# A change to a kernel

A Trainium2 kernel in raw Bass. Each change is traced through the code before it is run; then its result is given, and at the end why.

## The inputs

From the reference program:

~~~python
D_MODEL = 1024
BATCH = 1
SEQ = 1024
DEPTH = 2
DEC_BATCH = 8
DEC_SEQ = 16
PAST_LEN = 256
CHUNK = 64
HEAD_DIM = 64
D_MIX = D_MODEL
D_CONV = D_MIX // 4
CONV_WIDTH = 3
D_ATTN = D_MIX // 2
ATTN_HEADS = D_ATTN // HEAD_DIM
KV_HEADS = 2
GQA_GROUP = ATTN_HEADS // KV_HEADS
D_KV = KV_HEADS * HEAD_DIM
WINDOW = 128
WIN_CHUNKS = WINDOW // CHUNK
ROPE_DIM = HEAD_DIM // 4
ROPE_THETA = 500000.0
D_GMLP = D_MIX // 4
GMLP_HEADS = D_GMLP // HEAD_DIM
GMLP_CHUNK = 128
D_FF = 4 * D_MODEL
D_IN_PROJ = 3 * D_CONV + D_ATTN + 2 * D_KV + 2 * D_GMLP
EPS = 1e-6
kernel_name = "hymba_style_streaming_conv_swa_gmlp"
_drawn_inputs = setup_inputs
def setup_inputs(seed: int = 0) -> dict:
    key = jax.random.key(seed)
    ks = jax.random.split(key, 20)
    f32 = jnp.float32
    def nrm(k, shape, s):
        return jax.random.normal(k, shape, f32) * s
    w_buf = min(WINDOW, PAST_LEN)
    return {
        "x_prompt": nrm(ks[0], (BATCH, SEQ, D_MODEL), 1.0),
        "x_sample": nrm(ks[1], (DEC_BATCH, DEC_SEQ, D_MODEL), 1.0),
        "cache_conv": nrm(ks[2], (DEPTH, DEC_BATCH, CONV_WIDTH - 1, D_CONV), 1.0),
        "cache_k": nrm(ks[3], (DEPTH, DEC_BATCH, w_buf, KV_HEADS, HEAD_DIM), 1.0),
        "cache_v": nrm(ks[4], (DEPTH, DEC_BATCH, w_buf, KV_HEADS, HEAD_DIM), 1.0),
        "w_norm1": 1.0 + nrm(ks[5], (DEPTH, D_MODEL), 0.02),
        "w_in": nrm(ks[6], (DEPTH, D_MODEL, D_IN_PROJ), D_MODEL ** -0.5),
        "w_conv": nrm(ks[7], (DEPTH, CONV_WIDTH, D_CONV), CONV_WIDTH ** -0.5),
        "attn_sinks": nrm(ks[8], (DEPTH, ATTN_HEADS), 1.0),
        "gmlp_ln_g": 1.0 + nrm(ks[9], (DEPTH, D_GMLP), 0.02),
        "gmlp_ln_b": nrm(ks[10], (DEPTH, D_GMLP), 0.02),
        "w_spatial": nrm(ks[11], (DEPTH, GMLP_HEADS, GMLP_CHUNK, GMLP_CHUNK), GMLP_CHUNK ** -0.5),
        "b_spatial": 1.0 + nrm(ks[12], (DEPTH, GMLP_HEADS, GMLP_CHUNK), 0.1),
        "w_group_norm": 1.0 + nrm(ks[13], (DEPTH, D_MIX), 0.02),
        "w_out": nrm(ks[14], (DEPTH, D_MIX, D_MODEL), D_MIX ** -0.5),
        "w_norm2": 1.0 + nrm(ks[15], (DEPTH, D_MODEL), 0.02),
        "w_ff1": nrm(ks[16], (DEPTH, D_MODEL, D_FF), D_MODEL ** -0.5),
        "w_ff2": nrm(ks[17], (DEPTH, D_FF, D_MODEL), D_FF ** -0.5),
        "w_norm_final": 1.0 + nrm(ks[18], (D_MODEL,), 0.02),
    }
def setup_inputs(seed=0):
    import zlib
    import numpy as np
    out = dict(_drawn_inputs(seed))
    spreads = {}
    factors = {'attn_sinks': 6.944,
     'gmlp_ln_g': 21.339,
     'gmlp_ln_b': 20.396,
     'w_group_norm': 2.885,
     'w_norm2': 2.678,
     'w_norm_final': 24.488}
    for name, (base, spread) in spreads.items():
        noise = np.random.default_rng([zlib.crc32(name.encode()), seed]).standard_normal(out[name].shape)
        drawn = base * np.exp(spread * noise) if base else spread * noise
        out[name] = __import__('jax').numpy.asarray(drawn.astype(out[name].dtype))
    for name, factor in factors.items():
        out[name] = (out[name] * factor).astype(out[name].dtype)
    return out
~~~

## The kernel

This version passes the check below. Parts that the changes do not touch are left out, as marked.

~~~python
from contextlib import ExitStack
import numpy as np
import concourse.bass as bass
from concourse import mybir
F32 = mybir.dt.float32
F32R = mybir.dt.float32r
ALU = mybir.AluOpType
ACT = mybir.ActivationFunctionType
AX_X = mybir.AxisListType.X
P = 128
D = 1024
SEQ = 1024
# ... lines 13 to 16 left out
CHUNK = 64
# ... lines 18 to 24 left out
T = (SEQ + DEC_BATCH * DEC_SEQ) // P
TS = T - 1
ROWS = T * P
KD = D // P
GROUPS = 3
# ... lines 30 to 32 left out
KEYS_S = CHUNK + DEC_SEQ
LEAD = 3
MASKED = -3.0e38
COL_CONV, COL_Q, COL_KV, COL_U, COL_END = 0, 768, 1280, 1536, 2048
LAG = (1, 4)
U_KVG, U_U, U_CONV, U_Q, U_OUT, U_FF, U_END = 0, 8, 12, 24, 32, 48, 60
# ... lines 39 to 71 left out
    def tick(self, key=None):
        if self.now["l"] == 0:
            self.n += self.by
            self.seen[key] = self.n
        return self.sem, self.by
    def at(self, key):
        n = self.plan.get(key, self.by)
        return self.sem, self.now["l"] * self.plan.get("total", self.by) + n + self.base
# ... lines 80 to 88 left out
def program(nc, io, plan):
# ... lines 90 to 93 left out
    with ExitStack() as ctx:
# ... lines 95 to 111 left out
        h_all = place("h_all", [P, 2, KD, ROWS], F32R)
# ... lines 113 to 129 left out
        S = place("S", [P, 2, HEADS * P], at=base_n)
# ... lines 131 to 140 left out
        base_h = base_u - 2 * KD * ROWS * 4
        ring_all = place("ring_all", [P, 2, KD, ROWS], F32R, at=base_h)
        b_all = place("b_all", [P, 2, KD, ROWS], at=base_h)
        z_all = place("z_all", [P, 2, KD, ROWS], F32R, at=base_h)
# ... lines 145 to 156 left out
        y_rows = [b_all[:, h, k:k + 2, 0:512] for h in range(2) for k in range(0, KD, 2)]
# ... lines 158 to 165 left out
        part = [place(f"part{p}", [P, 512], at=base_u + 2048 * p) for p in range(HALF)]
# ... lines 167 to 183 left out
        gcT = place("gcT", [P, KD])
# ... lines 185 to 206 left out
        ps = ctx.enter_context(nc.psum_tensor("ps", [P, 8, 512], F32))
# ... lines 208 to 213 left out
        def sig(name, by=1, primed=None):
            return Signal(nc, ctx, name, plan, now, by, primed)
# ... lines 216 to 243 left out
        last_landed = plain("last_landed")
        op_hi, op_lo = plain("op_hi"), plain("op_lo")
        z_hi_done, z_lo_done, z_used = plain("z_hi_done"), plain("z_lo_done"), plain("z_used")
        part_set = plain("part_set")
        t_made = plain("t_made")
        pair_done, x_added, e_added = plain("pair_done"), plain("x_added"), plain("e_added")
        layer_in = sig("layer_in", 16)
        g1_in = sig("g1_in", 16)
        g2_in = sig("g2_in", 16)
        mid_in = sig("mid_in", 16)
        diag_in = sig("diag_in", 16)
        vs_in = sig("vs_in", 16)
        conv_sent = sig("conv_sent", 16)
        outs = sig("outs", 16)
        norm_ss, norm_ms, norm_r, xn_ready = sig("norm_ss"), sig("norm_ms"), sig("norm_r"), sig("xn_ready", primed=primed)
        norm_T, norm_hi, norm_lo = sig("norm_T", primed=primed), sig("norm_hi"), sig("norm_lo")
        conv_full, a_done, z_done, yc_done = sig("conv_full"), sig("a_done"), sig("z_done"), sig("yc_done")
        cc_T, cc_done, zst_T, zst_out = sig("cc_T"), sig("cc_done"), sig("zst_T"), sig("zst_out")
        gate_in = sig("gate_in", 16)
        kvg_full, kn_raw, v_done = sig("kvg_full"), sig("kn_raw"), sig("v_done")
        k_rot, kT_full, kT_done = sig("k_rot"), sig("kT_full"), sig("kT_done")
        prep_T, ws_done, kc_done, ws_zero = sig("prep_T"), sig("ws_done"), sig("kc_done"), sig("ws_zero")
        vg_done, mv_done, ve_done, rln_done = sig("vg_done"), sig("mv_done"), sig("ve_done"), sig("rln_done")
        vn_ready, mixed_full, mixed_out = sig("vn_ready"), sig("mixed_full"), sig("mixed_out")
        u_full, u_raw, ygT_done = sig("u_full"), sig("u_raw"), sig("ygT_done")
        q_full, qn_raw, q_rot, qT_full, qT_done = (sig("q_full"), sig("qn_raw"), sig("q_rot"), sig("qT_full"),
                                                   sig("qT_done"))
        sc_full, mx_done, exp_done, p_ready = sig("sc_full"), sig("mx_done"), sig("exp_done"), sig("p_ready")
        pT_full, pT_done, vmix_set = sig("pT_full"), sig("pT_done"), sig("vmix_set")
        pv_full, yat_done, sq_done, sq_sum = sig("pv_full"), sig("yat_done"), sig("sq_done"), sig("sq_sum")
        mix_hi, mix_lo = sig("mix_hi"), sig("mix_lo", primed=primed)
        ssm_full, sg_done, rg_done = sig("ssm_full"), sig("sg_done"), sig("rg_done")
        out_full, out_acc = sig("out_full"), sig("out_acc")
        dve_step = plain("dve_step")
        next_ss, next_ms, next_r = plain("next_ss"), plain("next_ms"), plain("next_r")
        fin_in, fin_y = plain("fin_in"), plain("fin_y")
        fin_out = plain("fin_out")
        block = ctx.enter_context(nc.Block())
        def tile(t):
            return slice(t * P, (t + 1) * P)
        def sides_of(n, t):
            return [(n, t, 0), (n, t, 2)]
        def attn_of(n, t):
            return [(n, t, 1)]
        def out_table():
            order = [key for t in range(7) for key in sides_of(0, t)] + attn_of(0, 0) + sides_of(0, 7)
            order += attn_of(0, 1) + sides_of(0, TS) + [key for t in range(2, T) for key in attn_of(0, t)]
            order += [key for t in range(LEAD) for key in sides_of(1, t)]
            for t in range(T):
                order += attn_of(1, t) + (sides_of(1, t + LEAD) if t + LEAD < T else [])
            banks = [0, 2] * 3 + [3, 4, 0, 2] * T
            banks = banks[:3 * T] + [1, 0, 2, 3] * T
            table, last = {}, {}
            for key, bank in zip(order, banks):
# ... lines 298 to 369 left out
        def gain_of(i):
            if not U_OUT <= i < U_OUT + 16:
                return None
            part, j = (i - U_OUT) // 4 % 2, (i - U_OUT) % 4
            k = 2 + j if part else (0, 1, 6, 7)[j]
# ... lines 375 to 382 left out
        def _(sp):
# ... lines 384 to 409 left out
            def cols_unit(n, shift, ks, k0, c0):
                s = n % RAW
                dst = raw[:, s, :].rearrange("p (k e) -> p k e", k=4)
                unit(n, shift, dst, ks[bass.ds(k0, 4), :, bass.ds(c0, P)].rearrange("k p e -> p k e"))
            def w1_units(n, shift, f0):
                for c in range(2):
                    for hk in range(2):
                        cols_unit(n + 2 * c + hk, shift, ff1_k, now["l"] * KD + 4 * hk, f0 + c * P)
            def store_ops(b, ks):
                for k in ks:
# ... lines 420 to 425 left out
            def store_raw(b):
                parts = row_parts(b)
                sp.wait_ge(q_done, now["l"] * CHUNKS + 2 * b + 2)
                for k, name in enumerate(ROW_RAW):
                    sp.dma_start(ff_raw[now["l"], k, b], parts[name]).then_inc(raw_sent[b % 2], 16)
# ... lines 431 to 458 left out
            def f_units(b):
# ... lines 460 to 463 left out
                for j in range(4):
                    c, hk = divmod(j, 2)
                    k0, c0 = now["l"] * KD + 4 * hk, (2 * b + c) * P
# ... lines 467 to 472 left out
            def bring_x(part):
                tiles = (slice(0, HALF), slice(HALF, T))[part]
                sp.dma_start(x[:, tiles, :], x_kept[now["l"], tiles].rearrange("t p d -> p t d")).then_inc(
                    x_back[part], 16)
# ... lines 477 to 480 left out
            for l in range(DEPTH):
                now["l"] = l
                for k in range(KD):
# ... lines 484 to 504 left out
                for c in range(2):
                    for hk in range(2):
                        cols_unit(U_U + 2 * c + hk, 0, in_k, l * KD + 4 * hk, COL_U + c * P)
                for cb in range(6):
                    if cb == 0:
# ... lines 510 to 512 left out
                        for b in range(DEC_BATCH):
                            load(kc[64 * (b % 2):64 * (b % 2) + 64, b // 2, :],
                                 cache_k[l, b, CHUNK:2 * CHUNK].rearrange("r h d -> r (h d)"), mid_in, "last")
                    col = COL_CONV + (cb % 3) * 256 + (cb // 3) * P
                    for hk in range(2):
                        cols_unit(U_CONV + 2 * cb + hk, 0, in_k, l * KD + 4 * hk, col)
                for k in range(KD):
                    rows_unit(U_Q + k, 0, in_rows, l * D + k * P, COL_Q, 512)
                sp.wait_ge(*mixed_full.at(TS))
                sp.nop(nofuse=True)
                load(vs[0:64], cache_v[l, :, CHUNK:2 * CHUNK].rearrange("b r h d -> r b (h d)"),
# ... lines 524 to 526 left out
                for n in range(2):
                    for part in range(2):
                        for j in range(4):
                            i = U_OUT + 8 * n + 4 * part + j
                            cols = slice(n * 512, n * 512 + 512)
                            s = i % RAW
                            if part == 1:
# ... lines 534 to 604 left out
            for k, t in enumerate(final_order(DEPTH)):
# ... lines 606 to 704 left out
        def _(act):
# ... lines 706 to 743 left out
            def norm_high(w, t):
                for h, bank in enumerate(norm_banks(w, t)):
# ... lines 746 to 782 left out
            def rows_high(b, ks):
                l = now["l"]
                parts = row_parts(b)
                for k in ks:
# ... lines 787 to 790 left out
                    nc.scalar.activation(row_op[:, o % 3, 0, :], parts[name], ACT.Copy).then_inc(row_hi, 1)
# ... lines 792 to 811 left out
            def z_high(grp, js):
                act.wait_ge(b_in["b12"], 16 * (now["l"] * FGROUPS + grp + 1))
                act.wait_ge(z_used, 2 * (now["l"] * FGROUPS + grp) + js[0] // 2)
                for j in js:
                    nc.scalar.activation(zh[j % 2], b12[:, j, :].rearrange("p (a n) -> p a n", a=KD),
# ... lines 817 to 854 left out
            def copy_part(n, p):
# ... lines 856 to 863 left out
                nc.scalar.activation(part[p][:], ps[:, pair_bank(n, p), :], ACT.Copy).then_inc(part_set, 1)
# ... lines 865 to 900 left out
            for l in range(DEPTH):
# ... lines 902 to 940 left out
                nc.scalar.activation(kcT[:], ps[:, 3, :], ACT.Copy).then_inc(*kc_done.tick())
                def conv_a(c):
# ... lines 943 to 945 left out
                    for g in range(GROUPS):
                        act.wait_ge(*(conv_full.at((3 * c, g)) if g < GROUPS - 1 else released(U_CONV + 6 * c + 1)))
                        if c == 1:
                            act.wait_ge(*yc_done.at((0, GROUPS - 1)))
# ... lines 950 to 961 left out
                split(range(U_Q, U_Q + 2))
                conv_a(1)
                split(range(U_Q + 2, U_Q + 6))
                conv_state(1)
                split(range(U_Q + 6, U_Q + 8))
                def copy_q(t):
                    act.wait_ge(*(q_full.at(t) if t < TS else released(U_Q + 7)))
# ... lines 969 to 973 left out
                def copy_qT(t):
                    act.wait_ge(*qT_full.at(t))
                    if t >= 1:
                        act.wait_ge(*sc_full.at(t - 1))
                    src = ps[:, 2, :]
                    if t < TS:
                        nc.scalar.activation(qT[:], src, ACT.Copy).then_inc(*qT_done.tick(t))
                    else:
                        sv = src.rearrange("p (h b q) -> p b h q", h=G4, b=DEC_BATCH)
                        dv = qT[:].rearrange("p (b h q) -> p b h q", b=DEC_BATCH, h=G4)
                        nc.scalar.activation(dv, sv, ACT.Copy).then_inc(*qT_done.tick(t))
# ... lines 985 to 995 left out
                def mixed_high(t):
                    act.wait_ge(*pv_full.at(t))
                    if t >= 1:
                        act.wait_ge(*mix_lo.at(t - 1))
                        act.wait_ge(*sq_done.at(t - 1))
                    nc.scalar.activation(yat[:], ps[:, 7, :].rearrange("p (h n) -> p h n", h=G4),
                                         ACT.Copy).then_inc(*yat_done.tick(t))
                    nc.scalar.activation(hTh[:, 0:2, tile(t)], yc[:, :, tile(t)], ACT.Copy)
                    act.wait_ge(*yat_done.at(t))
                    nc.scalar.activation(hTh[:, 2:6, tile(t)], yat[:], ACT.Copy)
                    nc.scalar.activation(hTh[:, 6:8, tile(t)], ygT[:, :, tile(t)], ACT.Copy).then_inc(*mix_hi.tick(t))
                def squares_of(t):
                    if t >= 1:
                        act.wait_ge(*ssm_full.at(t - 1))
                    nc.scalar.activation(sq6[:, 0:2, :], yc[:, :, tile(t)], ACT.Square)
                    nc.scalar.activation(sqg[:], ygT[:, :, tile(t)], ACT.Square)
                    nc.scalar.activation(sq6[:, 2:6, :], yat[:], ACT.Square).then_inc(*sq_done.tick(t))
                def turned_back(t):
                    act.wait_ge(*pT_full.at(t))
                    if t >= 1:
                        act.wait_ge(*pv_full.at(t - 1))
                    n = P if t < TS else KEYS_S
                    nc.scalar.activation(pT[0:n, 0:512], ps[0:n, 5, :], ACT.Copy)
                    nc.scalar.activation(pT[0:n, 512:1024], ps[0:n, 6, :], ACT.Copy).then_inc(*pT_done.tick(t))
                for i in range(T):
                    if i == TS:
                        split(range(U_OUT, U_OUT + 2))
# ... lines 1023 to 1036 stand in the diff
                        turned_back(i - 2)
                split(range(U_OUT + 4, U_OUT + 8))
                exponentials(TS)
                for t in (TS - 2, TS - 1):
                    mixed_high(t)
                    squares_of(t)
                    turned_back(t + 1)
                mixed_high(TS)
                squares_of(TS)
                split(range(U_OUT + 8, U_OUT + 16))
                for t in range(T + 2):
                    if t >= 2:
                        norm_high(2, t - 2)
                    if t < T:
                        norm_sum(t)
                    if t in (TS - 2, TS - 1):
                        split([U_FF + t - TS + 2])
                    if t in (TS, T):
                        split([U_FF + t - TS + 2])
                split(range(ids_of_w1(1), ids_of_w1(1) + 4))
                relu_sq(0)
                for which in (0, 1):
                    for pair in range(2):
                        s_high(which, pair)
# ... lines 1061 to 1143 left out
        def _(dve):
            steps = [0]
            def link(ins):
                steps[0] += 1
                ins.then_inc(dve_step, 1)
                dve.wait_ge(dve_step, steps[0])
# ... lines 1150 to 1170 left out
            def norm_low(w, t):
                for h, bank in enumerate(norm_banks(w, t)):
# ... lines 1173 to 1177 left out
            def rotate(src, heads, t, done):
# ... lines 1179 to 1184 left out
                link(V.tensor_tensor(rtB[:, 0:heads, 8:16], v[:, :, 0:8], s1, ALU.mult))
# ... lines 1186 to 1206 left out
                        last = V.tensor_tensor(zs[:, :, 2:], bank[:, n:GW].rearrange("p (b q) -> p b q", b=DEC_BATCH),
                                               aT[:, SEQ:].rearrange("p (b q) -> p b q", b=DEC_BATCH), ALU.mult)
                    last.then_inc(*z_done.tick((c, g)))
            def conv_taps(c):
                dve.wait_ge(*z_done.at((c, GROUPS - 1)))
                dve.wait_ge(*layer_in.at("last"))
                for zv, yv in ((lambda j: zT[:, j:j + SEQ], aT[:, 0:SEQ]),
                               (lambda j: zs[:, :, j:j + DEC_SEQ],
                                aT[:, SEQ:].rearrange("p (b q) -> p b q", b=DEC_BATCH))):
                    link(V.tensor_scalar(yv, zv(0), wcT[:, c, 0:1], None, ALU.mult))
                    for j in (1, 2):
                        link(V.scalar_tensor_tensor(yv, zv(j), wcT[:, c, j:j + 1], yv, ALU.mult, ALU.add))
            def conv_gate(c):
                for g in range(GROUPS):
                    cb = 3 * c + 2
                    dve.wait_ge(*(conv_full.at((cb, g)) if g < GROUPS - 1 else released(U_CONV + 2 * cb + 1)))
                    V.tensor_tensor(yc[:, c, g * GW:(g + 1) * GW], ps[:, (0, 4)[cb % 2] + g, 0:GW],
                                    aT[:, g * GW:(g + 1) * GW], ALU.mult).then_inc(*yc_done.tick((c, g)))
            def scores_view(t):
                w = P if t < TS else KEYS_S
                return ps[:, 3:5, 0:4 * w].rearrange("p b (h n) -> p b h n", h=4), w
            def s_view(t, w):
                return S[:, t % 2, 0:8 * w].rearrange("p (b h n) -> p b h n", b=2, h=4)
            def by_head(v, w):
# ... lines 1231 to 1239 stand in the diff
                V.tensor_scalar(nmx[:], mx[:], -SC, None, ALU.mult)
                V.tensor_tensor(sd[:], sink[:, kind, :], mx[:], ALU.subtract).then_inc(*mx_done.tick(t))
            def softmax_norm(t):
                w = P if t < TS else KEYS_S
                dve.wait_ge(*exp_done.at(t))
                link(V.tensor_tensor(den[:], den[:], es[:], ALU.add))
                link(V.reciprocal(den[:], den[:]))
                V.tensor_tensor(s_view(t, w), s_view(t, w), by_head(den[:], w), ALU.mult).then_inc(*p_ready.tick(t))
            def value_rows(t):
                if t >= 1:
                    dve.wait_ge(*pv_full.at(t - 1))
                if t < TS:
                    V.tensor_copy(vmix[0:64, :], v_sb[0:64, t, :])
                    if t == 0:
                        ins = V.memset(vmix[64:128, :], 0.0)
                    else:
                        ins = V.tensor_copy(vmix[64:128, :], v_sb[64:128, t - 1, :])
                    ins.then_inc(*vmix_set.tick(t))
            def mixed_low(t):
                dve.wait_ge(*mix_hi.at(t))
                for k0, k1, src in ((0, 2, yc[:, :, tile(t)]), (2, 6, yat[:]),
                                    (6, 8, ygT[:, :, tile(t)])):
                    last = V.tensor_tensor(hTl[:, k0:k1, tile(t)], src, hTh[:, k0:k1, tile(t)].bitcast(F32),
                                           ALU.subtract)
                last.then_inc(*mix_lo.tick(t))
            def square_sums(t):
# ... lines 1266 to 1268 left out
                link(V.tensor_tensor(sq6[:, 2:4, :], sq6[:, 2:4, :], sq6[:, 4:6, :], ALU.add))
# ... lines 1270 to 1282 left out
            def add_sides(n, t):
                add_rows(n, t, 0)
                add_rows(n, t, 2)
# ... lines 1286 to 1316 left out
            def rows_low(b, ks):
                parts = row_parts(b)
                for k in ks:
                    o = row_number(b, k)
                    dve.wait_ge(row_hi, row_count(b, k))
                    V.tensor_tensor(row_op[:, o % 3, 1, :], parts[ROW_OPS[k]], row_op[:, o % 3, 0, :].bitcast(F32),
# ... lines 1323 to 1358 left out
            def s_make(which, pair):
                def rows(half, depth, part):
                    k = 4 * depth + 2 * pair
                    return h_all[:, part, k:k + 2, half * HR:(half + 1) * HR].bitcast(F32)
                out = s_full[which][:, 2 * pair:2 * pair + 2, :]
                if which == 0:
                    link(V.tensor_tensor(out, rows(1, 0, 0), rows(1, 1, 0), ALU.add))
                    link(V.tensor_tensor(out, out, rows(1, 0, 1), ALU.add))
                    ins = V.tensor_tensor(out, out, rows(1, 1, 1), ALU.add)
                elif which == 1:
# ... lines 1369 to 1371 left out
                    link(V.tensor_tensor(out, first, rows(0, 0, 0), ALU.subtract))
                    ins = V.tensor_tensor(out, out, rows(0, 0, 1), ALU.subtract)
                elif which == 2:
                    link(V.tensor_tensor(out, rows(0, 0, 0), rows(1, 0, 0), ALU.subtract))
                    link(V.tensor_tensor(out, out, rows(0, 0, 1), ALU.add))
                    ins = V.tensor_tensor(out, out, rows(1, 0, 1), ALU.subtract)
                else:
# ... lines 1379 to 1381 left out
                    link(V.tensor_tensor(out, rows(0, 1, 0), second[:, 0], ALU.subtract))
                    link(V.tensor_tensor(out, out, second[:, 1], ALU.subtract))
# ... lines 1384 to 1451 left out
            def z_low(grp, j):
                dve.wait_ge(z_hi_done, (now["l"] * FGROUPS + grp) * HALF + j + 1)
                V.tensor_tensor(zl[j % 2], b12[:, j, :].rearrange("p (a n) -> p a n", a=KD), zh[j % 2].bitcast(F32),
                                ALU.subtract).then_inc(z_lo_done, 1)
            def add_pair(n, p):
# ... lines 1457 to 1466 left out
                if kind == "P1":
                    dve.wait_ge(part_set, (now["l"] * FGROUPS + grp) * HALF + p + 1)
                    ins = V.tensor_tensor(left, part[p][:], left, ALU.add)
# ... lines 1470 to 1474 left out
                elif kind == "P6":
                    link(V.tensor_tensor(part[p][:], bank, part[p][:], ALU.add))
                    ins = V.tensor_tensor(right, part[p][:], right, ALU.add)
                elif kind == "P3":
                    ins = V.tensor_tensor(right, bank, right, ALU.add)
                elif kind == "P7":
                    link(V.tensor_tensor(part[p][:], bank, part[p][:], ALU.add))
                    rows = x[:, HALF + p, :].rearrange("p (n d) -> p n d", n=2)
                    ins = V.tensor_tensor(rows, part[p][:].unsqueeze(1).broadcast_to([P, 2, 512]), rows, ALU.add)
# ... lines 1484 to 1495 left out
            for l in range(DEPTH):
                now["l"] = l
                def gate_moments(t):
                    dve.wait_ge(*vg_done.at(t))
                    link(V.bn_stats(bst[:], vn[:, t % 3, :]))
# ... lines 1501 to 1503 left out
                def gate_norm(t):
# ... lines 1505 to 1508 left out
                    link(V.scalar_tensor_tensor(row, row, mv[:, t % 2, 0:1], lng[:], ALU.subtract, ALU.mult))
# ... lines 1510 to 1561 left out
                        rotate(kn[:, i % 2, :], 2, i, k_rot)
                        gate_moments(i)
                split(range(U_CONV, U_CONV + 4))
                gate_norm(TS)
                mix_out(TS - 2)
                u_gate(0, 0)
                mix_out(TS - 1)
                u_gate(0, 1)
                mix_out(TS)
                u_gate(0, 2)
                split(range(U_CONV + 4, U_CONV + 6))
                for g in range(GROUPS):
                    u_gate(1, g)
                split(range(U_CONV + 6, U_CONV + 8))
                conv_z(0)
                split(range(U_CONV + 8, U_CONV + 10))
                conv_taps(0)
                split(range(U_CONV + 10, U_CONV + 12))
                conv_gate(0)
                split(range(U_Q, U_Q + 4))
                conv_z(1)
                split(range(U_Q + 4, U_Q + 6))
                conv_taps(1)
                conv_gate(1)
                split(range(U_Q + 6, U_Q + 8))
                V.tensor_scalar(sink[:, 1, :], ones[:], sink1[:, 0:1], 8.0, ALU.mult, ALU.mult)
                link(V.tensor_scalar(sink[:, 0, :], sink[:, 0, :], 8.0, None, ALU.mult))
                def group_scale(t):
                    dve.wait_ge(*ssm_full.at(t))
                    V.tensor_scalar(sg[:, t, 0:1], ps[:, 1, 0:1], 1.0 / 256, EPS, ALU.mult, ALU.add)
                    V.tensor_scalar(sg[:, t, 1:2], ps[:, 1, 1:2], 1.0 / 512, EPS, ALU.mult, ALU.add)
                    V.tensor_scalar(sg[:, t, 2:3], ps[:, 1, 2:3], 1.0 / 256, EPS, ALU.mult,
                                    ALU.add).then_inc(*sg_done.tick(t))
# ... lines 1595 to 1617 stand in the diff
                add_sides(0, 1)
                value_rows(TS - 1)
                softmax_norm(TS)
                mixed_low(TS - 2)
                add_sides(0, 2)
                group_scale(TS - 3)
                square_sums(TS - 2)
                add_sides(0, 3)
                split(range(U_OUT + 4, U_OUT + 8))
                group_scale(TS - 2)
                mixed_low(TS - 1)
                add_sides(0, 4)
                square_sums(TS - 1)
                add_sides(0, 5)
                mixed_low(TS)
                group_scale(TS - 1)
                add_sides(0, 6)
                add_attn(0, 0)
                square_sums(TS)
                add_sides(0, 7)
                group_scale(TS)
                add_attn(0, 1)
                add_sides(0, TS)
                for t in range(2, T):
# ... lines 1642 to 1644 left out
                for t in range(LEAD):
                    add_sides(1, t)
                    if t < 2:
                        split(range(U_OUT + 12 + 2 * t, U_OUT + 14 + 2 * t))
                for t in range(T + 2):
                    if t < T:
                        add_attn(1, t)
                    if t + LEAD < T:
                        add_sides(1, t + LEAD)
# ... lines 1654 to 1796 left out
        def _(pe):
# ... lines 1798 to 1803 left out
            def rows_by_cols(out, t, first_id, ks, cols=512, sum_of=None, at=None):
                sum_of = sum_of or ks
                for n, k in enumerate(ks):
                    i = first_id + (k if at is None else at + n)
                    if t == 0:
                        unit_ready(i)
                    s = i % 8
                    ins = product(out, hTh[:, k, tile(t)], hTl[:, k, tile(t)], wh[:, s, 0:cols], wl[:, s, 0:cols],
                                  k == sum_of[0], k == sum_of[-1])
                    if t == TS:
                        ins.then_inc(w_used.sem, 1)
                return ins
            def cols_by_rows(out, g, first_id, ks=range(KD)):
                for k in ks:
# ... lines 1818 to 1821 left out
                    ins = product(out, wh[:, i % 8, w0:w0 + P], wl[:, i % 8, w0:w0 + P],
                                  hTh[:, k, g * GW:(g + 1) * GW], hTl[:, k, g * GW:(g + 1) * GW],
                                  k == 0, k == KD - 1)
# ... lines 1825 to 1827 left out
            def norm_turn(w, t):
# ... lines 1829 to 1831 left out
                for k in range(KD):
# ... lines 1833 to 1835 left out
            def conv_cols(cb, g):
                if cb >= 2:
                    c, kind = divmod(cb - 2, 3)
                    pe.wait_ge(*(a_done, z_done, yc_done)[kind].at((c, g)))
# ... lines 1840 to 1868 left out
                    pe.wait_ge(*ws_zero.at(None))
                else:
                    pe.wait_ge(*mixed_out.at(t - 1))
                if t == TS:
                    pe.wait_ge(*diag_in.at("last"))
                pe.wait_ge(*vn_ready.at(t))
                for g in range(4):
                    rows, c = slice(64 * (g % 2), 64 * (g % 2) + 64), g // 2
                    ins = pe.matmul(ps[rows, 7, c * P:(c + 1) * P], vn[:, t % 3, g * HD:(g + 1) * HD], w[:, g, :],
                                    start=True, stop=True)
                ins.then_inc(*mixed_full.tick(t))
            def q_turn(t):
                pe.wait_ge(*q_rot.at(t))
                if t >= 1:
                    pe.wait_ge(*qT_done.at(t - 1))
                else:
                    pe.wait_ge(*z_done.at((1, 2)))
                for h in range(G4):
                    ins = pe.transpose(ps[:, 2, h * P:(h + 1) * P], qn[:, h * P:(h + 1) * P], ident[:])
                ins.then_inc(*qT_full.tick(t))
            def scores(t):
                pe.wait_ge(*qT_done.at(t))
                if t >= 1:
                    pe.wait_ge(*exp_done.at(t - 1))
                else:
                    pe.wait_ge(*kc_done.at(None))
                    pe.wait_ge(*yc_done.at((1, 2)))
                pe.nop(nofuse=True)
                k0 = t * P
                for h in range(G4):
                    if t == TS:
                        break
                    c0 = h * P
                    sides = [(ps[:, 3 + g, :], slice(64 * g, 64 * g + 64)) for g in range(2)]
                    for bank, rows in sides:
                        pe.matmul(bank[0:64, c0:c0 + 64], qT[rows, c0:c0 + 64], kT[rows, k0:k0 + 64], start=True,
                                  stop=True)
                    for bank, rows in sides:
                        ins = pe.matmul(bank[64:128, c0:c0 + P], qT[rows, c0 + 64:c0 + P], kT[rows, k0:k0 + P],
                                        start=True, stop=True)
                    if t > 0:
                        for bank, rows in sides:
                            ins = pe.matmul(bank[0:64, c0 + 64:c0 + P], qT[rows, c0:c0 + 64], kT[rows, k0 - 64:k0],
                                            start=True, stop=True)
                if t == TS:
                    for b in range(DEC_BATCH):
                        bank = ps[:, 3 + b // 4, (b % 4) * KEYS_S:(b % 4 + 1) * KEYS_S]
                        for g in range(2):
                            rows = slice(64 * g, 64 * g + 64)
                            qb = qT[rows, b * 64:(b + 1) * 64]
                            pe.matmul(bank[rows, 0:64], qb, kcT[rows, b * 64:(b + 1) * 64], start=True, stop=True)
                            ins = pe.matmul(bank[rows, 64:80], qb, kT[rows, k0 + 16 * b:k0 + 16 * b + 16],
                                            start=True, stop=True)
                ins.then_inc(*sc_full.tick(t))
# ... lines 1923 to 1931 left out
            def values(t):
# ... lines 1933 to 1941 left out
                if t < TS:
                    for g in range(2):
                        rows = slice(64 * g, 64 * g + 64)
                        for half, vv in enumerate((vmix[:, rows], v_sb[:, t, rows])):
# ... lines 1946 to 1952 left out
                            ins = pe.matmul(out[rows, :, 16 * b:16 * b + 16], vs[0:KEYS_S, b, rows],
                                            pT[0:KEYS_S, b * P + 64 * g:b * P + 64 * g + 64], start=True, stop=True)
                ins.then_inc(*pv_full.tick(t))
            def group_sums(t):
                pe.wait_ge(*sq_sum.at(t))
                if t >= 1:
                    pe.wait_ge(*sg_done.at(t - 1))
                for rows in (slice(0, 64), slice(64, P)):
                    pe.matmul(ps[rows, 1, 0:1], sq6[:, 0, rows], ones[:, 0:1], start=True, stop=True)
                for rows in (slice(0, 64), slice(64, P)):
                    pe.matmul(ps[rows, 1, 1:2], sq6[:, 2, rows], ones[:, 0:1], start=True, stop=True)
                for rows in (slice(0, 64), slice(64, P)):
                    ins = pe.matmul(ps[rows, 1, 2:3], sqg[:, 0, rows], ones[:, 0:1], start=True, stop=True)
                ins.then_inc(*ssm_full.tick(t))
            def out_bank(n, t, grp):
                bank, before, ready = OUT[n, t, grp]
                if before is not None:
                    pe.wait_ge(*out_acc.at(before))
                elif bank == 0:
                    pe.wait_ge(*qn_raw.at(TS))
                elif bank == 2:
                    pe.wait_ge(*qT_done.at(TS))
                elif bank == 1:
                    pe.wait_ge(*sg_done.at(TS))
# ... lines 1977 to 1986 stand in the diff
            def attn_rows(n, t):
                ins = rows_by_cols(out_bank(n, t, 1), t, U_OUT + 8 * n + 4, (2, 3, 4, 5), at=0)
                if t < TS:
                    ins.then_inc(*out_full.tick((n, t, 1)))
            def ff1(b, groups=range(GROUPS), chunks=(0, 1)):
                l = now["l"]
                for cc in chunks:
                    c = 2 * b + cc
                    for g in groups:
                        if c >= 2:
                            pe.wait_ge(*relu_done.count(l * 2 * CB * GROUPS + h_count(c - 2, g)))
                        ins = cols_by_rows(ps[:, 3 * cc + g, 0:GW], g, ids_of_w1(b) + 2 * cc)
                        if g < GROUPS - 1:
                            ins.then_inc(h1_full, 1)
            def ff1_by_depth(b):
                l, i0 = now["l"], ids_of_w1(b)
                for k in range(KD):
                    for cc in range(2):
                        i = i0 + 2 * cc + k // 4
                        w0 = (k % 4) * P
                        if k % 4 == 0:
                            unit_ready(i)
                        for g in range(GROUPS):
                            if k == 0:
                                pe.wait_ge(*relu_done.count(l * 2 * CB * GROUPS + h_count(2 * b + cc - 2, g)))
                            cols = slice(g * GW, (g + 1) * GW)
                            ins = product(ps[:, 3 * cc + g, 0:GW], wh[:, i % 8, w0:w0 + P], wl[:, i % 8, w0:w0 + P],
                                          hTh[:, k, cols], hTl[:, k, cols], k == 0, k == KD - 1)
                            if k == KD - 1 and g < GROUPS - 1:
# ... lines 2016 to 2045 left out
            def z_rows(grp, js):
# ... lines 2047 to 2049 left out
                for j in js:
                    pe.wait_ge(z_lo_done, (now["l"] * FGROUPS + grp) * HALF + j + 1)
                    ins = product(ps[:, 3, :].rearrange("p (a n) -> p a n", a=KD), last_in[:, j, 0, 0, :],
# ... lines 2053 to 2102 left out
            for l in range(DEPTH):
# ... lines 2104 to 2109 left out
                for t in range(T + LAG[l]):
# ... lines 2111 to 2126 left out
                    if i >= 0:
# ... lines 2128 to 2130 left out
                        ins = rows_by_cols(ps[:, 4 + i % 2, :], i, U_KVG, list(range(KD)))
# ... lines 2132 to 2144 left out
                    spatial_mix(TS - 2 + g)
                for g in range(GROUPS):
                    u_cols(1, g)
                for cb in range(6):
                    for g in range(GROUPS):
                        conv_cols(cb, g)
                        if cb == 1 and g == 0:
                            pe.wait_ge(*mid_in.at("last"))
                            pe.wait_ge(*mixed_out.at(TS))
                            pe.nop(nofuse=True)
                            for c in range(2):
                                ins = pe.transpose(ps[:, 7, 16 * c:16 * c + 16], ccin[0:16, c * P:(c + 1) * P],
                                                   ident[0:16, 0:16])
                            ins.then_inc(*cc_T.tick())
                            for b in range(4):
                                ins = pe.transpose(ps[:, 3, b * P:(b + 1) * P], kc[:, b, :], ident[:])
                            ins.then_inc(*prep_T.tick("kc"))
                        if cb == 5 and g == 0:
                            pe.wait_ge(*z_done.at((1, 0)))
                            rows_by_cols(ps[:, 0, :], 0, U_Q, range(0, 4), sum_of=range(KD))
                    if cb == 2:
                        conv_state(0)
                conv_state(1)
                rows_by_cols(ps[:, 0, :], 0, U_Q, range(4, 6), sum_of=range(KD))
# ... lines 2169 to 2181 stand in the diff
                    if i >= 3:
                        values(i - 3)
                    if i >= 2:
# ... lines 2185 to 2192 stand in the diff
                p_turn(TS - 1)
                group_sums(TS - 3)
                side_rows(0, 2)
                side_rows(0, 3)
                values(TS - 1)
                p_turn(TS)
                group_sums(TS - 2)
                side_rows(0, 4)
                side_rows(0, 5)
                values(TS)
                side_rows(0, 6)
                group_sums(TS - 1)
                attn_rows(0, 0)
                side_rows(0, 7)
                group_sums(TS)
                attn_rows(0, 1)
                side_rows(0, TS)
                for t in range(2, T):
                    attn_rows(0, t)
                for t in range(LEAD):
                    side_rows(1, t)
                for t in range(T + 2):
                    if t < T:
                        attn_rows(1, t)
                    if t + LEAD < T:
                        side_rows(1, t + LEAD)
# ... lines 2219 to 2255 left out
def kernel(**inputs):
# ... lines 2257 to 2261 left out
    for _ in range(2):
# ... lines 2263 to 2266 left out
        args += [nc.dram_tensor(f"out_{i}", shape, F32, kind="ExternalOutput").ap() for i, shape in enumerate(_OUTS)]
# ... lines 2268 to 2272 left out
~~~

## The check

Each version is built for the chip and then run in the instruction-level simulator with its race detector on. The run must end, and the outputs must be finite and agree with the reference within bounds. A version can fail by a data race, a semaphore race, a deadlock, NaN or inf, wrong values, a read of memory that it has not written, or a refusal by the build. The simulator fills memory that was never written with NaN and refuses most reads of bytes that still belong to an earlier tile. The race detector takes semaphore waits and drains, with what follows from them, as order. Queue order serves between TensorE's matmuls and transposes, except in the row-tile case below; on another engine it does not order a compute instruction's write after an earlier compute instruction's read, whatever the distance. It also counts as data races, when nothing orders them, two engines on one PSUM bank and 32-partition quadrant, reads included; two matmuls from different row tiles of one tiling mode into one bank and quadrant; and two Pool instructions in which different Q7 cores both read or both write the same 16 partitions, the cores being counted from each operand's start partition. A wait on an engine's compute instruction covers its earlier compute instructions. Most reads of SBUF or PSUM bytes last written under another tensor's name are refused, padding included.

## Change 1, to the kernel above

~~~diff
--- before.py
+++ after.py
@@ -1023,14 +1023,13 @@
                     copy_q(i)
                     if i == TS:
                         split(range(U_OUT + 2, U_OUT + 4))
-                    if i >= 3:
+                    if 3 <= i < TS:
                         mixed_high(i - 3)
-                    if i == TS:
-                        copy_qT(TS)
                     if i >= 1:
                         exponentials(i - 1)
-                    if i < TS:
-                        copy_qT(i)
+                    copy_qT(i)
+                    if i == TS:
+                        mixed_high(i - 3)
                     if i >= 3:
                         squares_of(i - 3)
                     if i >= 2:
@@ -1231,9 +1230,11 @@
                 return v.rearrange("p (b h) -> p b h", b=2).unsqueeze(3).broadcast_to([P, 2, 4, w])
             def softmax_max(t):
                 v, w = scores_view(t)
+                if t == 0:
+                    dve.wait_ge(*kc_done.at(None))
+                    dve.wait_ge(*yc_done.at((1, GROUPS - 1)))
+                    link(V.memset(ps[0:64, 3:5, :].rearrange("p b (h n) -> p (b h) n", h=4)[:, :, CHUNK:P], MASKED))
                 dve.wait_ge(*sc_full.at(t))
-                if t == 0:
-                    link(V.memset(ps[0:64, 3:5, :].rearrange("p b (h n) -> p (b h) n", h=4)[:, :, CHUNK:P], MASKED))
                 kind = 0 if t < TS else 1
                 link(V.tensor_reduce(mx[:].rearrange("p (b h) -> p b h", b=2), v, AX_X, ALU.max))
                 link(V.tensor_tensor(mx[:], mx[:], sink[:, kind, :], ALU.max))
@@ -1595,23 +1596,27 @@
                 for i in range(T):
                     if i == TS:
                         split(range(U_OUT, U_OUT + 2))
+                    if i == TS:
+                        softmax_max(i - 1)
                     dve.wait_ge(*qn_raw.at(i))
                     rotate(qn[:], HEADS, i, q_rot)
-                    if i >= 1:
+                    if 1 <= i < TS:
                         softmax_max(i - 1)
                     if i == TS:
                         split(range(U_OUT + 2, U_OUT + 4))
                     if i >= 2:
                         value_rows(i - 2)
+                    if i == TS:
+                        softmax_norm(i - 1)
+                        add_sides(0, 0)
                     if i >= 3:
                         mixed_low(i - 3)
-                    if i >= 1:
+                    if 1 <= i < TS:
                         softmax_norm(i - 1)
                     if i >= 4 and i < TS:
                         group_scale(i - 4)
                     if i >= 3 and i < TS:
                         square_sums(i - 3)
-                add_sides(0, 0)
                 softmax_max(TS)
                 group_scale(TS - 4)
                 square_sums(TS - 3)
@@ -1977,10 +1982,11 @@
                 else:
                     pe.wait_ge(*exp_done.at(TS))
                 return ps[:, bank, :]
-            def side_rows(n, t):
+            def side_rows(n, t, parts=(0, 1)):
                 if n == 0:
                     pe.wait_ge(*mix_lo.at(t))
-                for part, (grp, ks) in enumerate(((0, (0, 1)), (2, (6, 7)))):
+                for part in parts:
+                    grp, ks = ((0, (0, 1)), (2, (6, 7)))[part]
                     ins = rows_by_cols(out_bank(n, t, grp), t, U_OUT + 8 * n, ks, at=2 * part)
                     if t < TS:
                         ins.then_inc(*out_full.tick((n, t, grp)))
@@ -2169,13 +2175,17 @@
                 pe.wait_ge(*z_done.at((1, 1)))
                 rows_by_cols(ps[:, 1, :], 1, U_Q, range(0, 4), sum_of=range(KD))
                 rows_by_cols(ps[:, 0, :], 0, U_Q, range(6, KD), sum_of=range(KD)).then_inc(*q_full.tick(0))
-                for i in range(T):
-                    if i >= 1:
+                rows_by_cols(ps[:, 1, :], 1, U_Q, range(4, 7), sum_of=range(KD))
+                q_turn(0)
+                rows_by_cols(ps[:, 1, :], 1, U_Q, range(7, KD), sum_of=range(KD)).then_inc(*q_full.tick(1))
+                scores(0)
+                rows_by_cols(ps[:, 0, :], 2, U_Q, range(0, 2), sum_of=range(KD))
+                for i in range(2, T):
+                    if i >= 2:
                         q_turn(i - 1)
-                        if i >= 2:
+                        if i >= 3:
                             pe.wait_ge(*qn_raw.at(i - 1))
-                        ins = rows_by_cols(ps[:, 1 if i == 1 else 0, :], i, U_Q,
-                                           list(range(KD) if i >= 2 else range(KD // 2, KD)), sum_of=range(KD))
+                        ins = rows_by_cols(ps[:, 0, :], i, U_Q, range(2 if i == 2 else 0, KD), sum_of=range(KD))
                         if i < TS:
                             ins.then_inc(*q_full.tick(i))
                         scores(i - 1)
@@ -2185,8 +2195,9 @@
                         p_turn(i - 2)
                     if i >= 4:
                         group_sums(i - 4)
+                side_rows(0, 0, parts=(0,))
                 q_turn(TS)
-                side_rows(0, 0)
+                side_rows(0, 0, parts=(1,))
                 scores(TS)
                 side_rows(0, 1)
                 values(TS - 2)
~~~

### Trace

1. The hunks, in the diff's order.
- ScalarE loop: for `i == TS`, `exponentials(7)` now precedes `copy_qT(TS)` and `mixed_high(5)` follows both. Touches qT, bank 2, bank 7, yat, hTh.
- `softmax_max`: the `t == 0` memset of `ps[0:64, 3:5]` moves above `dve.wait_ge(*sc_full.at(t))` and gains waits on `kc_done` and `yc_done.at((1, 2))`. Touches banks 3 and 4, partitions 0 to 63.
- VectorE loop: for `i == TS`, `softmax_max(7)` moves above `rotate`; `softmax_norm(7)` and `add_sides(0, 0)` move above `mixed_low(5)`.
- `side_rows` gains `parts`; the default keeps the other callers unchanged.
- TensorE head: trip 1 is peeled; tile 1 is split into k 4 to 6 and k 7 around `q_turn(0)`; k 0 to 1 of tile 2 go into bank 0 before the loop, which starts at 2.
- TensorE tail: `side_rows(0, 0)` is split around `q_turn(TS)`.

2. Constants. T = (1024 + 8·16)/128 = 9, TS = 8, KD = 8, GROUPS − 1 = 2, CHUNK = 64, P = 128.

3. The moved memset, what it covers. The view `"p b (h n) -> p (b h) n"` with h = 4 gives n = 128, and `[:, :, CHUNK:P]` selects columns c0+64 to c0+127 of each head, in banks 3 and 4, partitions 0 to 63, that is quadrants 0 and 1. The value is fp32 and VectorE may write 4-byte elements to PSUM, so the operand is legal.

4. Against earlier users of the banks. The ScalarE read `activation(kcT[:], ps[:, 3, :], ...)` ticks `kc_done`, and the memset now waits on it. `conv_gate(1)` has cb = 5 and reads banks `(0, 4)[1] + g` = 4, 5, 6 on VectorE; the wait on `yc_done.at((1, 2))` is a wait on the last of those reads and covers the earlier ones. The write after read is closed on both banks by these two lines.

5. Against `scores(0)`: is the memset ordered with the matmuls into the same banks? For t = 0, `scores` waits on `qT_done.at(0)`, `kc_done.at(None)` and `yc_done.at((1, 2))`, then writes `bank[0:64, c0:c0 + 64]` and `bank[64:128, c0:c0 + P]` for banks 3 and 4. The first of these writes quadrants 0 and 1, the same bank and quadrants as the memset, at disjoint columns. In the passing version `dve.wait_ge(*sc_full.at(0))` put the memset after all these matmuls. That wait now stands after the memset, so TensorE before VectorE is no longer given.

6. The other direction needs a wait by TensorE, direct or through another engine, on something VectorE does at or after the memset. The VectorE order by trips: i = 0 gives `rotate` for tile 0 (ticks `q_rot` 0); i = 1 gives the wait on `qn_raw.at(1)`, `rotate` for tile 1 (ticks `q_rot` 1), then `softmax_max(0)` with the memset. The memset increments only `dve_step`, through `link`, and only `dve` waits on it there. The TensorE waits in `q_turn(0)` and `scores(0)` are `q_rot.at(0)`, `z_done`, `qT_done.at(0)`, `kc_done` and `yc_done`. All VectorE ticks among them are issued before the memset. `qT_done.at(0)` comes from `copy_qT(0)`, which waits on `qT_full.at(0)`, behind `q_rot.at(0)` only. No chain leads from the memset to `scores(0)`.

7. Is TensorE before VectorE given by a longer chain? The memset stands behind `qn_raw.at(1)`, ticked by `copy_q(1)`, which waits on `q_full.at(1)`. That tick rides on the k = 7 product of tile 1, issued just before `scores(0)`, so it covers nothing of `scores(0)`. ScalarE ahead of `copy_q(1)` runs `copy_q(0)` and `copy_qT(0)`; the `sc_full` wait in `copy_qT` holds only for t ≥ 1, and `exponentials(0)` comes after `copy_q(1)`. The rest of `copy_q` and the head of `rotate` are left out. In the printed lines the memset and the matmuls of `scores(0)` are unordered in both directions. The Trainium skill, page "PSUM — Partial Sum Buffer", states that two engines on one bank and quadrant collide even at disjoint columns, and the check counts this pair as a data race whatever the timing.

8. The early product of tile 2: `rows_by_cols(ps[:, 0, :], 2, U_Q, range(0, 2), ...)` overwrites bank 0, which `copy_q(0)` reads. `q_turn(0)` waits on `q_rot.at(0)`, and `rotate` for tile 0 stands behind `dve.wait_ge(*qn_raw.at(0))`; the read has completed by that chain. The wait on `qn_raw.at(1)` dropped for i = 2 concerned tile 1, which sits in bank 1, so bank 0 did not need it.

9. Accumulation flags. `k == sum_of[0]` starts only at k = 0. Tile 1: k 0 to 3, 4 to 6, 7 in bank 1, with `q_turn(0)` in between writing bank 2. Tile 2: k 0 to 1, then `q_turn(1)` into bank 2, then k 2 to 7 in bank 0. No starting matmul lands in an open bank in the printed lines, and every k appears once. `unit_ready` runs at t = 0 for k 6 and 7 before tile 1 uses them. Trips 3 to 8 keep the `qn_raw.at(i - 1)` wait and the full range.

10. Bank 2 at the tail. The first keys are (0, 0, 0) in bank 0 and (0, 0, 2) in bank 2. Part 0 waits on `qn_raw.at(TS)` before writing bank 0; part 1 follows `q_turn(TS)` and waits on `qT_done.at(TS)`. In `rows_by_cols`, `w_used` ticks only at `t == TS`, so the split leaves its count alone.

11. Deadlock at i = 8? ScalarE: `copy_q(8)`, `exponentials(7)`, `copy_qT(8)`, `mixed_high(5)`. `softmax_max(7)` needs `sc_full` 7 from TensorE trip 8, whose waits (`q_rot` 7, `qn_raw` 7, `qT_done` 7, `exp_done` 6) are met in earlier trips. `rotate` for tile 8 then frees `q_turn(TS)`, `copy_qT(8)` frees part 1, and `add_sides(0, 0)` gets both `out_full` ticks without `mixed_low(5)`. `mixed_high(5)` needs `pv_full` 5 from `values(5)` in trip 8, ahead of the tail. The bodies of `split`, `exponentials` and `add_rows` are left out. The printed waits form no cycle.

12. `mx`, `nmx` and `sd` rewritten by the earlier `softmax_max(7)`: `sc_full.at(7)` follows `scores(7)`, which waits on `exp_done.at(6)`, so the reads of `exponentials(6)` are over. `softmax_max(TS)` follows `softmax_norm(7)` and its wait on `exp_done.at(7)`.

13. Weighing. One fault stands: the VectorE memset and the TensorE matmuls of `scores(0)` share banks 3 and 4, quadrants 0 and 1, with no semaphore between them, on every schedule, in layer 0. The other reorderings close on quoted waits, and the columns are disjoint, so values alone would not show it. The forecast is a data race on PSUM at the first attention tile.

Verdict before the run: it fails with a data race (chance of passing: 5 in 100).

### Result

The version failed with a data race.

~~~text
PsumBankConflict: PSUM bank conflict (core 0): DVE WRITE(ps) and the earlier PE WRITE(ps) both use PSUM bank 3, partitions 0-31, and nothing orders them: the earlier instruction is PE instruction #990 and engine DVE is only synchronized with PE instructions through #977.
Prior Instruction I-13099 :  PE Matmult out=[dt.float32@ps_set+1920:[[4096, 64], [1, 64]]] in=[dt.float32@kT_60_set:[[1152, 64], [1, 64]], dt.float32@qT_66_set+384:[[512, 64], [1, 64]]] start_tensor_calc=True stop_tensor_calc=True tile_size=(64, 64) tile_position=(0, 0) 
Current Instruction I-6423 : DVE Memset wait:S[yc_done]>=6 out=[dt.float32@ps_set+1600:[[4096, 64], [128, 8], [1, 64]]] mode=Const constant=4284592614  update:S[dve_step]++1
~~~

## Trying a fix

Step 5 to 7 found this fault. The prior instruction I-13099 is a `scores(0)` matmul into bank 3 at partitions 0 to 63 (PE instruction #990); the DVE `Memset` I-6423 carries `yc_done` >= 6, and its order with PE reaches only #977.

~~~diff
--- before.py
+++ after.py
@@ -1231,8 +1231,4 @@
             def softmax_max(t):
                 v, w = scores_view(t)
-                if t == 0:
-                    dve.wait_ge(*kc_done.at(None))
-                    dve.wait_ge(*yc_done.at((1, GROUPS - 1)))
-                    link(V.memset(ps[0:64, 3:5, :].rearrange("p b (h n) -> p (b h) n", h=4)[:, :, CHUNK:P], MASKED))
                 dve.wait_ge(*sc_full.at(t))
                 kind = 0 if t < TS else 1
@@ -1600,4 +1596,8 @@
                         softmax_max(i - 1)
                     dve.wait_ge(*qn_raw.at(i))
+                    if i == 0:
+                        dve.wait_ge(*kc_done.at(None))
+                        dve.wait_ge(*yc_done.at((1, GROUPS - 1)))
+                        link(V.memset(ps[0:64, 3:5, :].rearrange("p b (h n) -> p (b h) n", h=4)[:, :, CHUNK:P], MASKED))
                     rotate(qn[:], HEADS, i, q_rot)
                     if 1 <= i < TS:
~~~

The memset now precedes the `q_rot` tick of tile 0, on which `q_turn(0)` waits ahead of `scores(0)`, so it is ordered before every matmul there; `qn_raw.at(0)` keeps it behind earlier users of banks 3 and 4. The matmuls write other columns or partitions and clear only bits, so the mask stays. No wait of TensorE is added and no count changes. A left-out body or a hidden second fault is the remaining risk, a modest one. Chance of passing: 85 in 100.

The patched version passed the check.

The pass confirms that an order from the memset to `scores(0)` is enough: it is a cure, with no check loosened, though it was not run on a chip. The memset stays ahead of `sc_full.at(0)`; the price is that `rotate` for tile 0 and `q_turn(0)` now wait behind it, whereas in change 1 it stood after both, by `qn_raw.at(1)`. That `qn_raw.at(0)` covers earlier users of banks 3 and 4 rests on the left-out part of `copy_q`. The `kc_done` and `yc_done` waits close the earlier reads of these banks in the printed lines.

## Why change 1 failed

Two engines that touch one PSUM bank and quadrant need a semaphore order in one direction, whatever the columns. The rule comes from the check and from the Trainium skill, page "PSUM — Partial Sum Buffer". Before the change, `dve.wait_ge(*sc_full.at(t))` ahead of the memset supplied that order.

On a chip an overlap raises a collision error and mostly drops the VectorE write, by the same page (not run).

The trace in hindsight. Steps 5 to 7 decided it. One clause of step 6 is inexact: `qT_full.at(0)` does not stand behind `q_rot.at(0)` only, since `q_turn(0)` also waits on `z_done.at((1, 2))`. That tick is also issued before the memset, so the step's conclusion holds.

Step 7 left open the left-out parts of `copy_q` and `rotate`; the message settles that they give no order over the reported matmul. Step 9 rested on the left-out `product` and `unit_ready`, step 11 on the left-out `split`, `exponentials` and `add_rows`. The trace named no second fault. The patched version keeps the reorderings of steps 8 to 12 and passes, so they hold together in the simulator's check; no run tested one of them alone.

To carry over. When a VectorE write into PSUM is moved above the wait that ordered it after a group of matmuls, check that a semaphore now orders it against those matmuls in one direction, by bank and quadrant, even where the columns are disjoint.
